# A change to a kernel

A Trainium2 kernel in raw Bass. Each change is traced through the code before it is run; then its result is given, and at the end why.

## The inputs

From the reference program:

~~~python
D_MODEL = 1024
BATCH = 1
SEQ = 256
DEPTH = 1
D_MIX = D_MODEL
D_POOL = D_MIX // 2
D_ATTN = D_MIX - D_POOL
POOL_WINDOWS = (2, 4, 8, 16)
N_POOL_GROUPS = len(POOL_WINDOWS)
POOL_GROUP_DIM = D_POOL // N_POOL_GROUPS
HEAD_DIM = 64
N_HEADS = D_ATTN // HEAD_DIM
DILATION_PAIRS = ((128, 1), (512, 4), (2048, 16))
Q_BLOCK = 128
D_PROJ_IN = D_POOL + 3 * D_ATTN
D_FF = 2816
N_MOD = 9
EPS = 1e-6
DEPTH_2 = 2
N_MIXERS = 2
N_HEADS_2 = D_MODEL // HEAD_DIM
MIX_WIDTH = N_HEADS_2 * HEAD_DIM
N_KV_A = max(1, N_HEADS_2 // 8)
N_KV_B = max(1, N_HEADS_2 // 4)
WINDOW = 128
MOBA_BLOCK = 256
MOBA_TOPK = 3
MOBA_Q_CHUNK = 16
ROPE_THETA = 10000.0
NORM_EPS = 1e-5
NEG = -1e30
N_LAYERS_A = (DEPTH_2 + 1) // 2
N_LAYERS_B = DEPTH_2 // 2
IN_A = 2 * MIX_WIDTH + 2 * N_KV_A * HEAD_DIM
IN_B = 2 * MIX_WIDTH + 2 * N_KV_B * HEAD_DIM
_drawn_inputs = setup_inputs
def setup_inputs(seed=0):
    out = dict(first_inputs(seed))
    for name, value in second_inputs(seed + 1).items():
        if name != "x":
            out[name + "_2"] = value
    return out
def setup_inputs(seed=0):
    import zlib
    import numpy as np
    out = dict(_drawn_inputs(seed))
    spreads = {}
    factors = {'b_ada': 2.69,
     'g_ffn1': 7.367,
     'g_mix': 4.872,
     'pool_scale': 5.284,
     'g_ffn2': 7.279,
     'norm_g_2': 8.0,
     'sinks_a_2': 5.317,
     'final_g_2': 2.943}
    for name, (base, spread) in spreads.items():
        noise = np.random.default_rng([zlib.crc32(name.encode()), seed]).standard_normal(out[name].shape)
        drawn = base * np.exp(spread * noise) if base else spread * noise
        out[name] = jnp.asarray(drawn.astype(out[name].dtype))
    for name, factor in factors.items():
        out[name] = (out[name] * factor).astype(out[name].dtype)
    return out
~~~

## The kernel

This version passes the check below. Parts that the changes do not touch are left out, as marked.

~~~python
from contextlib import ExitStack
import numpy as np
import concourse.bass as bass
from concourse import mybir
F32 = mybir.dt.float32
F32R = mybir.dt.float32r
ALU = mybir.AluOpType
ACT = mybir.ActivationFunctionType
AX_X = mybir.AxisListType.X
P = 128
S = 256
D = 1024
DC = D // P
F = 2816
UC = 256
UNIT = DC * UC
FB = F // UC
# ... lines 18 to 22 left out
MOD_UNITS = 9 * D // UC
MOD_START = 2 * D // UC
# ... lines 25 to 51 left out
MIX_NORM = {"pool": 1, "window": 4, "causal": 5}
def mixer_plan():
    u, p, r, h, g, y, z = 3 * FB, 0, 0, 0, 0, 0, 0
    mods = MOD_START
    plans = {}
    for name in ("pool", "window", "causal"):
# ... lines 58 to 66 stand in the diff
            for i in range(1, 4):
                order += [f"Q{i}", f"TPV{i - 1}", "ROTQ", f"Z{i}", f"SC{i}"]
            order += ["OUTA", "TPV3", "OUTB", "OUT1", "OUT2", "OUT3"]
        for what in order:
# ... lines 71 to 73 left out
            if kind in ("U", "K", "V", "KV", "Q", "Z", "W"):
                st.update(job=True, p=p, first=p == first_job)
# ... lines 76 to 86 left out
            elif kind in ("ROTK", "ROTQ"):
# ... lines 88 to 92 left out
            elif kind == "MOD":
                st["h"] = h
                mods = i + 2
            elif kind == "TPV":
# ... lines 97 to 99 left out
            elif kind in ("OUTA", "OUTB", "OUT"):
                st["u"] = u
                st["first_y"] = first_y
                if kind != "OUTA":
# ... lines 104 to 107 left out
        for st, after in zip(steps, steps[1:]):
            st["next"] = after
        if name == "pool":
            u += 3 * FB
        plans[name] = steps
# ... lines 113 to 127 stand in the diff
def build(nc, x, c, w_ada, b_ada, g_ffn1, w1_gate, w1_up, w1_down, g_mix, w_in, w_pool, pool_scale, w_out,
          g_ffn2, w2_gate, w2_up, w2_down, g_final, norm_g_2, w_in_a_2, sinks_a_2, w_in_b_2, w_out_2,
          final_g_2, shape_consts, out):
    with ExitStack() as ctx:
        def sb(name, shape, dt=F32):
            return ctx.enter_context(nc.sbuf_tensor(name, shape, dt))
        def sem(name):
            return ctx.enter_context(nc.semaphore(name))
        raw = sb("raw", [P, NS, UNIT])
# ... lines 137 to 143 stand in the diff
        sq = sb("sq", [P, 4, S])
        tn = sb("tn", [P, 4, S])
        std = sb("std", [P, S])
        rstd = sb("rstd", [P, S])
        xo = sb("xo", [P, 2, D])
# ... lines 149 to 169 left out
        gainT = sb("gainT", [P, 60])
        cT = sb("cT", [P, DC])
        mod = sb("mod", [P, 72])
# ... lines 173 to 179 stand in the diff
        nm = sb("nm", [P, 4, 2])
        den = sb("den", [P, 4, 2])
        esink = sb("esink", [P, 4, 2])
# ... lines 183 to 185 left out
        acc = [ctx.enter_context(nc.psum_tensor(f"acc{i}", [P, 512], F32)) for i in range(4)]
        sc = [ctx.enter_context(nc.psum_tensor(f"sc{i}", [P, 512], F32)) for i in range(2)]
        tp0 = ctx.enter_context(nc.psum_tensor("tp0", [P, 512], F32))
        stat = ctx.enter_context(nc.psum_tensor("stat", [P, 512], F32))
        tp = [tp0, acc[2]]
        rot_ps = acc[2]
# ... lines 192 to 197 stand in the diff
        ident = consts[:, C_IDENT:C_IDENT + P]
        rotation = consts[:, C_ROT:C_ROT + P]
        cos2 = consts[:, C_COS:C_COS + S].unsqueeze(1).to_broadcast([P, 2, S])
        sin2 = consts[:, C_SIN:C_SIN + S].unsqueeze(1).to_broadcast([P, 2, S])
# ... lines 202 to 204 left out
        start_slots = [ada[:, 0], ada[:, 1]] + [raw[:, n, :].rearrange("p (c n) -> p c n", c=DC) for n in (2, 0, 1)]
        c_mul = cT[:, :].unsqueeze(2).to_broadcast([P, DC, UC])
# ... lines 207 to 209 left out
        ffn_used = sem("ffn_used")
        consts_in = sem("consts_in")
# ... lines 212 to 217 stand in the diff
        ada_in = [sem(f"ada_in{s}") for s in range(2)]
        set_done = sem("set_done")
        rows_t = sem("rows_t")
        gains_done = sem("gains_done")
        c_done = sem("c_done")
        x_t = sem("x_t")
# ... lines 224 to 229 stand in the diff
        sq_done = sem("sq_done")
        sqs_done = sem("sqs_done")
# ... lines 232 to 279 left out
        in_w = {"pool": by_chunk(w_in[0]), "window": by_chunk(w_in_a_2[0]), "causal": by_chunk(w_in_b_2[0])}
        out_w = {"pool": by_chunk(w_out[0]), "window": by_chunk(w_out_2[0]), "causal": by_chunk(w_out_2[1])}
        first_col = {"pool": dict(U=0, Q=512, K=1024, V=1536), "window": dict(Q=0, KV=1024, Z=1280),
                     "causal": dict(Q=0, K=1024, V=1280, Z=1536)}
# ... lines 284 to 288 left out
        def head_place(mixer, local):
            kv = {"pool": local // 2, "window": local // 8, "causal": local // 4}[mixer]
            v = {"pool": local, "window": local // 8, "causal": local // 4}[mixer]
            return local % 2, kv, HD * v
        @block.sync
        def _(sp):
            def load_unit(u, view, add=0, reps=None):
                if u >= NS or reps is not None:
                    sp.wait_ge(lo_done, u - NS + 1 + (3 * reps if reps is not None else 0))
                sp.dma_start(raw[:, u % NS, :].rearrange("p (c n) -> p c n", c=view.shape[1]),
# ... lines 299 to 306 stand in the diff
            sp.dma_start(consts[:, 0:P], shape_consts[:, 0:P]).then_inc(consts_in, 16)
            sp.dma_start(rowsA, b_ada.rearrange("a (k p) -> (a k) p", p=P)).then_inc(rows_in, 16)
            sp.dma_start(xo[:, :, :], x[0].rearrange("(b p) n -> p b n", p=P)).then_inc(x_in, 16)
            for a in range(MOD_START):
                if a >= 5:
                    sp.wait_ge(macc_done, a - 4)
                sp.dma_start(start_slots[a % 5], w_ada_v[:, :, a * UC:(a + 1) * UC]).then_inc(ada0_in[a % 5], 16)
            sp.wait_ge(macc_done, 4)
            load_unit(0, ffn_w[0][0][:, :, 0:UC])
            sp.wait_ge(macc_done, 5)
            load_unit(1, ffn_w[0][1][:, :, 0:UC])
            sp.wait_ge(macc_done, 6)
            load_ada(8)
            sp.wait_ge(macc_done, MOD_START)
            for f in range(2):
                base = FFN_UNIT[f]
                gate, up, down = ffn_w[f]
                if f == 1:
                    load_unit(base, gate[:, :, 0:UC])
                    load_unit(base + 1, up[:, :, 0:UC])
                    load_ada(32)
                    load_ada(33)
                first = f == 0
                if first:
                    sp.dma_start(rows8(raw, 2), gate[:, :, UC:2 * UC]).then_inc(landed[2], 16)
# ... lines 332 to 339 stand in the diff
                        load_unit(u + 1, up[:, :, bass.ds(j * UC + UC, UC)], reps=j)
# ... lines 341 to 355 stand in the diff
                        n = st["i"] if st["kind"] != "OUTB" else 0
                        if st["kind"] in ("OUTB", "OUT"):
                            load_unit(st["u"], out_w[name][:, :, n * UC:(n + 1) * UC])
                        else:
                            at = first_col[name][st["kind"]] + n * UC
                            load_unit(st["u"], in_w[name][:, :, at:at + UC])
# ... lines 362 to 369 stand in the diff
                sp.dma_start(out[0].rearrange("(b p) n -> p b n", p=P)[:, :, j * UC:(j + 1) * UC],
                             xo[:, :, j * UC:(j + 1) * UC]).then_inc(out_sent, 16)
            sp.wait_ge(out_sent, 64)
        @block.gpsimd
        def _(pool):
            steps = [0]
            def link(ins):
# ... lines 377 to 386 stand in the diff
                    if m > 1:
                        pool.wait_ge(sqs_done, 3 * (k - 1) + m - 1)
                    first = sq[:, 0] if m == 1 else std[:, :]
                    nc.gpsimd.tensor_tensor(std[:, :], first, sq[:, m], ALU.add).then_inc(sqs_done, 1)
# ... lines 391 to 394 left out
            for a in range(MOD_START):
                if not by_act(a):
                    pool.wait_ge(ada0_in[a % 5], 16 * (a // 5 + 1))
                    nc.gpsimd.tensor_tensor(start_slots[a % 5], start_slots[a % 5], c_mul,
# ... lines 399 to 408 stand in the diff
                slope = 2.0 ** (-8.0 * (h + 1) / 8)
                link(nc.gpsimd.tensor_scalar(alibi[:, h % 2], consts[:, C_DIST:C_DIST + SW], -slope, None, ALU.mult))
                nc.gpsimd.tensor_tensor(alibi[:, h % 2], alibi[:, h % 2], consts[:, C_MULT:C_MULT + SW],
                                        ALU.add).then_inc(alibi_done, 1)
            def pooling(g):
                src = tmp[:, g]
                own = tmp[:, g, 8:8 + S]
                for i in range(g + 1):
                    to = pw[:, i % 2]
                    link(nc.gpsimd.tensor_tensor(to[:, 8:8 + S], src[:, 8:8 + S], src[:, 8 - 2 ** i:8 - 2 ** i + S],
                                                 ALU.add))
                    src = to
                win = src[:, 8:8 + S]
                link(nc.gpsimd.tensor_scalar(win, win, 1.0 / 2 ** (g + 1), None, ALU.mult))
                link(nc.gpsimd.tensor_tensor(win[:, 0:16], win[:, 0:16],
                                             consts[:, C_COUNT + 16 * g:C_COUNT + 16 * (g + 1)], ALU.mult))
# ... lines 425 to 431 stand in the diff
            bias(1)
            pool.wait_ge(hlo_done, FB)
            link(nc.gpsimd.memset(tmp[:, :, 0:8], 0.0))
            for st in PLANS["pool"]:
                if st["kind"] == "U":
                    pool.wait_ge(job_out, st["p"] + 1)
                    pooling(2 * st["i"])
                    pooling(2 * st["i"] + 1)
# ... lines 440 to 450 stand in the diff
        def _(act):
            def high(u, reps=None, by=None):
                if u >= UNITS:
                    return
                n = 16 * (u // NS + 1)
                act.wait_ge(landed[u % NS], n + 16 * reps if reps is not None else n)
                nc.scalar.activation(whi[:, u % NS], raw[:, u % NS], ACT.Copy).then_inc(hi_done, 1)
# ... lines 458 to 468 left out
            def deviation(k):
                act.wait_ge(ss_done, DC + 5 * k)
                eps = tiny[:, 0:1] if k <= 3 else tiny[:, 1:2]
                nc.scalar.activation(std[:, :], ss_ps, ACT.Sqrt, bias=eps, scale=1.0 / D).then_inc(std_done, 1)
# ... lines 473 to 477 left out
            def product(a):
                if a < MOD_START:
                    to = start_slots[a % 5]
                    act.wait_ge(ada0_in[a % 5], 16 * (a // 5 + 1))
                else:
                    to = ada[:, ADA_SLOT[a]]
                    act.wait_ge(ada_in[ADA_SLOT[a]], ada_landings(a))
                for ch in range(DC):
                    ins = nc.scalar.activation(to[:, ch], to[:, ch], ACT.Copy, scale=cT[:, ch:ch + 1])
                ins.then_inc(aprod_done, 1)
            def job(st):
# ... lines 489 to 494 left out
                elif kind == "K":
                    to = kd[:, 2 * i:2 * i + 2] if mixer == "pool" else kraw[:, :, :]
# ... lines 497 to 510 left out
                else:
                    if i:
                        act.wait_ge(ylo_done, st["y"])
                    for n in range(2):
                        ch = 48 + 2 * i + n
# ... lines 516 to 524 left out
            def duplicate(st):
                act.wait_ge(rope_done, st["r"] + 1)
                for half in range(2):
                    for src in range(2):
                        if st["mixer"] == "window":
                            to, of = kd[64 * half:64 * half + 64, src], kraw[64 * src:64 * src + 64, 0]
                        else:
                            to, of = kd[64 * half:64 * half + 64, src::2], kraw[64 * src:64 * src + 64, :]
# ... lines 533 to 559 left out
            def mixer(name):
                before = None
                for st in PLANS[name]:
# ... lines 563 to 567 left out
                    elif st["kind"] == "ROTK":
                        duplicate(st)
                    elif st["kind"] == "SC":
                        softmax(st)
                        if before["kind"] == "Z":
                            high(before["u"] + NS)
                    elif st["kind"] == "TPV":
                        early = before["kind"] == "Q"
                        outputs(st, early)
                        if early:
                            high(before["u"] + NS)
                    elif st["kind"] in ("OUTB", "OUT"):
                        j = st["i"]
                        if name == "causal":
# ... lines 582 to 585 left out
                            if j == 0:
                                load_sqrt(k)
                            squares(k, range(2 * j, 2 * j + 2))
# ... lines 589 to 596 stand in the diff
                base, n0 = FFN_UNIT[f], FB * f
                done = (FB * 3 - 1) * f
                def silu(i, reps=None):
                    add = reps if reps is not None else 0
                    if n0 + i > 0:
                        act.wait_ge(hid_done, n0 + i + add)
                    nc.scalar.activation(silu_g, sc[0][:, :].rearrange("p (b n) -> p b n", b=2),
                                         ACT.Silu).then_inc(silu_done, 1)
                def hidden_high(i, reps=None):
                    act.wait_ge(hid_done, n0 + i + 1 + (reps if reps is not None else 0))
                    nc.scalar.activation(hhi[:, :, :], hidden, ACT.Copy).then_inc(hhi_done, 1)
                act.wait_ge(ffn_used, done + 1)
                silu(0)
                high(base + 3)
# ... lines 611 to 626 stand in the diff
                rows = g.rearrange("a (k p) -> (a k) p", p=P)
                act.dma_start(rowsB[at:at + rows.shape[0], :], rows).then_inc(rows_in, 16)
            act.dma_start(rowsB[24:32, :], g_final.rearrange("(k p) -> k p", p=P)).then_inc(rows_in, 16)
            act.wait_ge(gains_done, 2)
            nc.scalar.activation(cT[:, :], gainT[:, 52:60], ACT.Silu).then_inc(c_done, 1)
# ... lines 632 to 635 left out
            product(1)
            deviation(0)
            product(3)
            product(5)
            product(7)
            high(0)
            norm_high(0)
            high(1)
            high(2)
# ... lines 645 to 647 left out
            high(FFN_UNIT[0] + 3 * FB + 2)
# ... lines 649 to 651 left out
            high(FFN_UNIT[1] + 2)
            ffn(1)
            deviation(3)
            high(FFN_UNIT[1] + 3 * FB + 2)
# ... lines 656 to 662 stand in the diff
            high(PLANS["causal"][0]["u"] + 2)
            mixer("causal")
            load_sqrt(7)
# ... lines 666 to 672 left out
            nc.scalar.activation(fst[:, 1], fst[:, 0], ACT.Sqrt, bias=tiny[:, 1:2], scale=1.0 / D).then_inc(fstd_done, 1)
        @block.vector
        def _(dve):
            steps = [0]
            def link(ins):
                steps[0] += 1
                ins.then_inc(dve_step, 1)
                dve.wait_ge(dve_step, steps[0])
            def low(u, reps=None):
                if u >= UNITS:
                    return
                dve.wait_ge(hi_done, u + 1 + (3 * reps if reps is not None else 0))
                nc.vector.tensor_tensor(wlo[:, u % NS], raw[:, u % NS], whi[:, u % NS].bitcast(F32),
                                        ALU.subtract).then_inc(lo_done, 1)
            def residual(k, chunks=range(DC)):
                for m in chunks:
# ... lines 689 to 693 left out
                    else:
                        gate = mod[:, 40 + m:41 + m] if k == 2 else gate_h[:, k // 2, m:m + 1]
                        ins = nc.vector.scalar_tensor_tensor(out=hT[:, m], in0=upd, scalar=gate, in1=hT[:, m],
                                                             op0=ALU.mult, op1=ALU.add)
                    ins.then_inc(res_done, 1)
            def inverse_deviation(k):
                dve.wait_ge(std_done, k + 1)
                link(nc.vector.reciprocal(rstd[:, :], std[:, :]))
            def normalise(k):
                if k > 0:
                    inverse_deviation(k)
                for m in range(DC + 1):
                    if m < DC:
                        if k == 3:
                            nc.vector.scalar_tensor_tensor(out=hT[:, m], in0=hT[:, m], scalar=norm_gain(k, m),
                                                           in1=rstd[:, :], op0=ALU.mult,
                                                           op1=ALU.mult).then_inc(res_done, 1)
# ... lines 711 to 713 left out
                        nc.vector.scalar_tensor_tensor(out=tn[:, m % 4], in0=hT[:, m], scalar=norm_gain(k, m),
                                                       in1=rstd[:, :], op0=ALU.mult, op1=ALU.mult).then_inc(t_done, 1)
                    if m > 0 and k != 3:
                        n = m - 1
                        dve.wait_ge(nhi_done, DC * tnum[k] + n + 1)
# ... lines 719 to 738 stand in the diff
            def coefficient(k):
                return nc.vector.scalar_tensor_tensor(
                    out=coefA[:, k], in0=mod[:, 24 * k + 8:24 * k + 16], scalar=1.0,
                    in1=gainT[:, gain_col[k]:gain_col[k] + 8], op0=ALU.add, op1=ALU.mult)
            def job(st):
# ... lines 744 to 748 left out
                elif st["kind"] == "Q" and st["next"]["kind"] in ("TPV", "ROTK") or st["next"]["kind"] == "SC":
# ... lines 750 to 752 left out
            def rope(st):
# ... lines 754 to 757 left out
                if one:
                    src, ps = kraw[:, 0], rot_ps[:, 0:S]
                    a, b, to, co, si = rope_c[:, 0], rope_s[:, 0], kraw[:, 0], cos1, sin1
                else:
                    src = kraw[:, :, :] if st["kind"] == "ROTK" else qraw[:, :, :]
                    ps = rot_ps[:, :].rearrange("p (b n) -> p b n", b=2)
                    a, b, co, si = rope_c, rope_s, cos2, sin2
                    to = kraw[:, :, :] if st["kind"] == "ROTK" else qT[:, :, :]
                nc.vector.tensor_tensor(a, src, co, ALU.mult).then_inc(dve_step, 1)
# ... lines 767 to 769 left out
                nc.vector.tensor_tensor(to, a, b, ALU.add).then_inc(rope_done, 1)
            def masked_max(st, n):
# ... lines 772 to 786 left out
                if st["mixer"] == "window":
                    head = st["local"] + n
                    nc.vector.tensor_scalar(nm[:, s], mx[:, s], sinks[:, head:head + 1], -1.0, ALU.max,
                                            ALU.mult).then_inc(nm_done, 1)
                else:
                    nc.vector.tensor_scalar(nm[:, s], mx[:, s], -1.0, None, ALU.mult).then_inc(nm_done, 1)
# ... lines 793 to 803 left out
            def outputs(st):
                for n in range(2):
# ... lines 806 to 815 left out
                    ch = y_chunk(st, n)
# ... lines 817 to 819 left out
            def mixer(name):
                before, query = None, None
                for st in PLANS[name]:
# ... lines 823 to 831 left out
                    elif kind == "SC":
# ... lines 833 to 843 left out
                    elif kind == "TPV":
# ... lines 845 to 847 left out
                    elif kind in ("OUTB", "OUT"):
                        if name != "causal":
                            residual(MIX_NORM[name] + 1, range(2 * st["i"], 2 * st["i"] + 2))
# ... lines 851 to 858 stand in the diff
            def gate(st):
                dve.wait_ge(job_out, st["p"] + 1)
                pair = acc[st["p"] % 2][:, :].rearrange("p (b n) -> p b n", b=2)
                nc.vector.scalar_tensor_tensor(out=sz[:, :, :], in0=sz[:, :, :], scalar=1.0, in1=pair, op0=ALU.add,
                                               op1=ALU.mult).then_inc(z_done, 1)
            def ffn(f):
                base, n0 = FFN_UNIT[f], FB * f
                done = (FB * 3 - 1) * f
                up_ps = sc[1][:, :].rearrange("p (b n) -> p b n", b=2)
                def hidden_product(i, reps=None):
                    add = reps if reps is not None else 0
                    dve.wait_ge(silu_done, n0 + i + 1 + add)
                    if n0 + i > 0:
                        dve.wait_ge(hlo_done, n0 + i + add)
                    nc.vector.tensor_tensor(hidden, silu_g, up_ps, ALU.mult).then_inc(hid_done, 1)
                def hidden_low(i, reps=None):
                    dve.wait_ge(hhi_done, n0 + i + 1 + (reps if reps is not None else 0))
                    nc.vector.tensor_tensor(hlo[:, :, :], hidden, hhi[:, :, :].bitcast(F32),
                                            ALU.subtract).then_inc(hlo_done, 1)
                low(base + 3)
                dve.wait_ge(ffn_used, done + 2)
                hidden_product(0)
# ... lines 881 to 887 stand in the diff
                        u = base + 2
                        low(u + 3, reps=j)
                        dve.wait_ge(ffn_used, 3 * j + (done + 4))
                        hidden_product(1, reps=j)
                        low(u + 4, reps=j)
                        hidden_low(1, reps=j)
# ... lines 894 to 907 stand in the diff
                    link(nc.vector.tensor_scalar(gate_h[:, 1], mod[:, 64:72], 0.5, None, ALU.mult))
                else:
                    dve.wait_ge(mod_done, 19)
                    link(nc.vector.tensor_scalar(gate_h[:, 0], mod[:, 16:24], 0.5, None, ALU.mult))
# ... lines 912 to 918 stand in the diff
            nc.vector.memset(tiny[:, 2:3], 0.0).then_inc(set_done, 1)
            dve.wait_ge(rows_t, 2)
# ... lines 921 to 926 left out
            for a in range(MOD_START):
                reduce_products(a)
                if a == 1:
                    inverse_deviation(0)
            mod_out(0, MOD_START)
            dve.wait_ge(mod_done, MOD_START)
            link(coefficient(0))
            normalise(0)
# ... lines 935 to 941 stand in the diff
            dve.wait_ge(tables_in, 16)
            mixer("pool")
            dve.wait_ge(mod_done, 32)
            link(coefficient(2))
            normalise(2)
            low(FFN_UNIT[1] + 2)
            ffn(1)
# ... lines 949 to 955 stand in the diff
            mixer("causal")
# ... lines 957 to 962 stand in the diff
                    ins = nc.vector.scalar_tensor_tensor(
                        out=xo[:, b, j * UC:(j + 1) * UC], in0=acc[j][:, b * S:(b + 1) * S],
                        scalar=fst[:, 2, b:b + 1], in1=fgain[:, j * UC:(j + 1) * UC], op0=ALU.mult, op1=ALU.mult)
                ins.then_inc(res_out, 1)
        @block.tensor
        def _(pe):
            mm = nc.tensor.matmul
            def split_product(to, stat_hi, stat_lo, mov_hi, mov_lo, first, last):
                mm(to, stat_hi, mov_hi, start=first, stop=False, skip_group_check=True)
                mm(to, stat_hi, mov_lo, start=False, stop=False, skip_group_check=True)
                return mm(to, stat_lo, mov_hi, start=False, stop=last, skip_group_check=True)
            def sum_squares(k, m, first, last=False):
                if m is None:
# ... lines 976 to 978 left out
                src = std[:, :] if m is None else sq[:, m % 4]
                mm(ss_ps, ones[:, :], src, start=first, stop=last).then_inc(ss_done, 1)
            def sums_within(k, n):
                if n == 6:
                    sum_squares(k, None, True)
                elif n == 7:
                    sum_squares(k, 4, False)
                    sum_squares(k, 5, False)
            def sums_after(k):
# ... lines 988 to 999 stand in the diff
                if k is not None:
                    order = [(m, ch) for ch in range(DC) for m in chunks]
                for m, ch in order:
                    if k is not None and m == 0:
                        pe.wait_ge(nlo_done, DC * tnum[k] + ch + 1)
                    at = slice(m * P, (m + 1) * P)
                    ins = split_product(bank[:, m * S:(m + 1) * S], hi[:, ch, at], lo[:, ch, at],
                                        nhi[:, ch], nlo[:, ch], ch == 0 and (k is None or m == 0), ch == DC - 1)
                return ins
            def project_rows(bank, slot, col, width, at0):
                hi, lo = rows8(whi, slot), rows8(wlo, slot)
                for b in range(2):
                    for ch in range(DC):
                        tok = slice(b * P, (b + 1) * P)
                        to = bank[:, at0 + b * width:at0 + (b + 1) * width]
                        w = slice(col, col + width)
                        mm(to, nhi[:, ch, tok], hi[:, ch, w], start=(ch == 0), stop=False, skip_group_check=True)
                        mm(to, nhi[:, ch, tok], lo[:, ch, w], start=False, stop=False, skip_group_check=True)
                        ins = mm(to, nlo[:, ch, tok], hi[:, ch, w], start=False, stop=(ch == DC - 1),
# ... lines 1019 to 1057 left out
            def rotate(st):
# ... lines 1059 to 1065 left out
                else:
                    src = kraw if st["kind"] == "ROTK" else qraw
                    mm(rot_ps[:, :], rotation, src[:, :, :].rearrange("p b n -> p (b n)"), start=True,
                       stop=True).then_inc(rot_done, 1)
            def scores(st, heads):
                if st["mixer"] == "pool":
                    pe.wait_ge(job_out, st["q"] + 1)
                    pe.wait_ge(mod_done, st["mods"])
# ... lines 1074 to 1076 left out
                for n in heads:
# ... lines 1078 to 1081 left out
                    part = slice(64 * half, 64 * half + 64)
# ... lines 1083 to 1093 left out
            def values(st, n):
# ... lines 1095 to 1099 left out
                part = slice(64 * half, 64 * half + 64)
                to = o_ps[n // 2]
# ... lines 1102 to 1117 left out
            def y_ready(st, ch):
                pe.wait_ge(ylo_done, st["first_y"] + (ch // 2 + 1 if ch < 4 else ch - 1)
# ... lines 1120 to 1129 left out
            def out_rows(st, j, b, chunks, last):
                hi, lo = rows8(whi, st["u"] % NS), rows8(wlo, st["u"] % NS)
                tok = slice(b * P, (b + 1) * P)
                to = acc[j][:, b * S:(b + 1) * S]
# ... lines 1134 to 1212 left out
            def ffn(f):
                base, n0, k = FFN_UNIT[f], FB * f, FFN_NORM[f]
                def gate(u, i, reps=None, norm=None):
                    add = reps if reps is not None else 0
                    pe.wait_ge(lo_done, u + 1 + 3 * add)
                    if n0 + i > 0:
                        pe.wait_ge(silu_done, n0 + i + add)
                    project(sc[0], u % NS, norm).then_inc(ffn_used, 1)
                def up(u, i, reps=None):
                    add = reps if reps is not None else 0
                    pe.wait_ge(lo_done, u + 1 + 3 * add)
                    if n0 + i > 0:
                        pe.wait_ge(hid_done, n0 + i + add)
                    project(sc[1], u % NS).then_inc(ffn_used, 1)
                def down(u, i, reps=None):
                    add = reps if reps is not None else 0
                    hi, lo = rows2(whi, u % NS), rows2(wlo, u % NS)
                    pe.wait_ge(lo_done, u + 1 + 3 * add)
                    pe.wait_ge(hlo_done, n0 + i + 1 + add)
# ... lines 1232 to 1237 left out
                gate(base, 0, norm=k)
                up(base + 1, 0)
                for bank in acc:
# ... lines 1241 to 1247 stand in the diff
                        for m, ins in down(base + 4, 0, reps=j):
                            if m == DC - 1:
                                ins.then_inc(ffn_used, 1)
# ... lines 1251 to 1257 stand in the diff
                    ins.then_inc(delta, 1)
                    if f == 0 and m == 5:
                        mod_sum(19, mod2_ps[:, 0:2])
                    if f == 1 and m == 1:
                        mod_sum(34, mod2_ps[:, 0:2])
                        mod_sum(35, mod2_ps[:, 2:4])
# ... lines 1264 to 1294 left out
def heads_before_rotations():
    done = 0
    for name in ("pool", "window", "causal"):
        for st in PLANS[name]:
            if st["kind"] == "TPV":
                done = st["h"] + 4
# ... lines 1301 to 1321 left out
~~~

## The check

Each version is built for the chip and then run in the instruction-level simulator with its race detector on. The run must end, and the outputs must be finite and agree with the reference within bounds. A version can fail by a data race, a semaphore race, a deadlock, NaN or inf, wrong values, a read of memory that it has not written, or a refusal by the build. The simulator fills memory that was never written with NaN and refuses most reads of bytes that still belong to an earlier tile. The race detector takes semaphore waits and drains, with what follows from them, as order. Queue order serves between TensorE's matmuls and transposes, except in the row-tile case below; on another engine it does not order a compute instruction's write after an earlier compute instruction's read, whatever the distance. It also counts as data races, when nothing orders them, two engines on one PSUM bank and 32-partition quadrant, reads included; two matmuls from different row tiles of one tiling mode into one bank and quadrant; and two Pool instructions in which different Q7 cores both read or both write the same 16 partitions, the cores being counted from each operand's start partition. A wait on an engine's compute instruction covers its earlier compute instructions. Most reads of SBUF or PSUM bytes last written under another tensor's name are refused, padding included.

## Change 1, to the kernel above

~~~diff
--- before.py
+++ after.py
@@ -58,9 +58,9 @@
         steps = []
         first_job, first_head, first_pair, first_y, first_rot = p, h, g, y, r
         if name == "pool":
-            order = ["U0", "MAC20", "U1", "K0", "MOD20", "MAC22", "K1", "V0", "MOD22", "MAC24", "Q0", "V1",
-                     "SC0", "W0", "W1", "MOD24", "MAC26", "Q1", "TPV0", "SC1", "OUTA", "MOD26", "TPV1", "MAC28",
-                     "OUTB", "OUT1", "MOD28", "MAC30", "OUT2", "MOD30", "OUT3"]
+            order = ["U0", "MAC24", "U1", "K0", "MOD24", "K1", "MAC26", "V0", "Q0", "MOD26", "V1", "SC0", "W0", "W1",
+                     "MAC28", "Q1", "TPV0", "SC1", "OUTA", "MOD28", "TPV1", "MAC30", "OUTB", "OUT1", "MOD30", "OUT2",
+                     "OUT3"]
         else:
             order = ["KV0", "Q0"] if name == "window" else ["K0", "V0", "Q0"]
             order += ["ROTK", "ROTQ", "Z0", "SC0"]
@@ -113,15 +113,23 @@
     assert u == 3 * FB + 12 + 3 * FB + 13 + 14
     return plans, u
 PLANS, UNITS = mixer_plan()
-ADA_SLOT = {a: 1 if 9 <= a < 20 else a % 2 for a in range(MOD_START, MOD_UNITS)}
+BY_POOL = (20, 21, 22, 23, 25, 27, 29, 31)
+BY_DVE = tuple(a for a in range(MOD_START, MOD_UNITS) if a not in BY_POOL)
+ADA_SLOT = {a: 0 if a in BY_POOL or a in (8, 32, 34) else 1 for a in range(MOD_START, MOD_UNITS)}
 def ada_landings(a):
     return 16 * sum(ADA_SLOT[n] == ADA_SLOT[a] for n in range(MOD_START, a + 1))
 def by_act(a):
-    return (a < MOD_START or 20 <= a < 32) and a % 2 == 1 or a == 22
+    return a % 2 == 1
 def products(a, act):
     return sum(by_act(n) == act for n in range(a + 1))
+def macc_slot(a):
+    if a < MOD_START:
+        return a % 2
+    if a in BY_POOL:
+        return 2 + BY_POOL.index(a) % 2
+    return 1 if 9 <= a < 20 else BY_DVE.index(a) % 2
 def slot_before(a):
-    return max([n for n in range(MOD_START, a) if ADA_SLOT[n] == ADA_SLOT[a]], default=-1) + 1
+    return max([n for n in range(MOD_START, a) if ADA_SLOT[n] == ADA_SLOT[a]], default=None)
 FFN_UNIT = (0, 3 * FB + 12)
 FFN_NORM = (0, 2)
 RESIDUAL = {1: 0, 2: 1, 3: 2, 5: 3}
@@ -137,7 +145,7 @@
         whi = sb("whi", [P, NS, UNIT], F32R)
         wlo = sb("wlo", [P, NS, UNIT], F32R)
         ada = sb("ada", [P, 2, DC, UC])
-        macc = sb("macc", [P, 2, UC])
+        macc = sb("macc", [P, 4, UC])
         hT = sb("hT", [P, DC, S])
         nhi = sb("nhi", [P, DC, S], F32R)
         nlo = sb("nlo", [P, DC, S], F32R)
@@ -173,7 +181,6 @@
         coefA = sb("coefA", [P, 3, DC])
         gate_h = sb("gate_h", [P, 2, DC])
         sinks = sb("sinks", [P, 16])
-        fgain = sb("fgain", [P, D])
         tiny = sb("tiny", [P, 4])
         junk = sb("junk", [P, 8])
         mx = sb("mx", [P, 4, 2])
@@ -192,6 +199,8 @@
         o_ps = [acc[3], stat]
         ss_ps = stat[:, 0:S]
         mod0_ps, mod1_ps, mod2_ps = sc[1][:, 0:16], stat[:, S:S + 4], sc[0][:, 0:4]
+        mod3_ps = stat[:, S + 8:S + 16]
+        fgain = ada[:, 0, 0:4, :].rearrange("p c n -> p (c n)")
         rope_c, rope_s = tn[:, 0:2], tn[:, 2:4]
         rowsA = kd[0:72, 0, 0:P]
         rowsB = kd[0:60, 1, 0:P]
@@ -212,6 +221,7 @@
         wpool_in = sem("wpool_in")
         tables_in = sem("tables_in")
         late_in = sem("late_in")
+        gain_in = sem("gain_in")
         rows_in = sem("rows_in")
         x_in = sem("x_in")
         ada0_in = [sem(f"ada0_in{s}") for s in range(5)]
@@ -224,6 +234,9 @@
         prod_done = sem("prod_done")
         aprod_done = sem("aprod_done")
         macc_done = sem("macc_done")
+        part_done = sem("part_done")
+        pmacc_done = sem("pmacc_done")
+        pmod_cols = sem("pmod_cols")
         mod_cols = sem("mod_cols")
         mod_done = sem("mod_done")
         res_done = sem("res_done")
@@ -299,8 +312,11 @@
                              view).then_inc(landed[u % NS], 16)
             def load_ada(a, reps=None):
                 col = a * UC if reps is None else reps * UC + a * UC
-                if slot_before(a):
-                    sp.wait_ge(macc_done, slot_before(a) + (reps if reps is not None else 0))
+                n = slot_before(a)
+                if n in BY_POOL:
+                    sp.wait_ge(pmacc_done, BY_POOL.index(n) + 1)
+                elif n is not None:
+                    sp.wait_ge(macc_done, MOD_START + BY_DVE.index(n) + 1 + (reps if reps is not None else 0))
                 sp.dma_start(ada[:, ADA_SLOT[a]], w_ada_v[:, :, bass.ds(col, UC)]).then_inc(ada_in[ADA_SLOT[a]], 16)
             sp.dma_start(rowsB[52:60, :], c.rearrange("a (k p) -> (a k) p", p=P)).then_inc(rows_in, 16)
             sp.dma_start(rowsB[0:8, :], g_ffn1.rearrange("a (k p) -> (a k) p", p=P)).then_inc(rows_in, 16)
@@ -332,8 +348,9 @@
                     load_ada(9)
                     load_unit(3, up[:, :, UC:2 * UC])
                     load_unit(4, down[:, 0:2, :])
+                    load_ada(20)
                     sp.dma_start(consts[:, P:C_END], shape_consts[:, P:C_END]).then_inc(tables_in, 16)
-                for start, end in ((1, FB - 1),) if first else ((0, 4), (4, FB - 1)):
+                for start, end in ((1, 3), (3, 5), (5, 7), (7, FB - 1)) if first else ((0, 4), (4, FB - 1)):
                     with sp.Fori(start, end) as j:
                         u = base + 2
                         load_unit(u, gate[:, :, bass.ds(j * UC + UC, UC)], reps=j)
@@ -341,15 +358,21 @@
                         load_unit(u + 2, down[:, bass.ds(j * 2, 2), :], reps=j)
                         if first:
                             load_ada(10, reps=j - 1)
+                    if first and end < FB - 1:
+                        load_ada(21 + (end - 3) // 2)
                     if end == 4:
                         load_ada(34)
                         load_ada(35)
                 load_unit(base + 32, down[:, 2 * (FB - 1):2 * FB, :])
                 if first:
                     sp.dma_start(wpool[:, :, :], w_pool[0].rearrange("g c d -> c g d")).then_inc(wpool_in, 16)
-                    ada_after = {3 * FB: (19,), 3 * FB + 1: (20,), 3 * FB + 2: (21,), 3 * FB + 5: (22, 23), 3 * FB + 7: (24, 25),
-                                 3 * FB + 9: (26, 27), 3 * FB + 10: (28, 29), 3 * FB + 11: (30, 31)}
+                    ada_after = {3 * FB: (19,), 3 * FB + 1: (24,), 3 * FB + 2: (25,), 3 * FB + 4: (26, 27),
+                                 3 * FB + 6: (28, 29), 3 * FB + 8: (30, 31)}
                 for name in ("pool",) if first else ("window", "causal"):
+                    if name == "causal":
+                        sp.wait_ge(macc_done, MOD_START + len(BY_DVE))
+                        sp.dma_start(fgain, final_g_2.rearrange("(a n) -> a n", a=1).to_broadcast([P, D])
+                                     ).then_inc(gain_in, 16)
                     for st in PLANS[name]:
                         if "u" not in st or st["kind"] == "OUTA":
                             continue
@@ -362,8 +385,6 @@
                         for a in ada_after.get(st["u"], ()):
                             load_ada(a)
                 if first:
-                    sp.dma_start(fgain[:, :], final_g_2.rearrange("(a n) -> a n", a=1).to_broadcast([P, D])
-                                 ).then_inc(late_in, 16)
                     sp.dma_start(sinks[:, :], sinks_a_2.to_broadcast([P, 16])).then_inc(late_in, 16)
             for j in range(4):
                 sp.wait_ge(res_out, j + 1)
@@ -377,10 +398,14 @@
                 steps[0] += 1
                 ins.then_inc(pool_step, 1)
                 pool.wait_ge(pool_step, steps[0])
-            def product(a, reps=None):
-                to = ada[:, ADA_SLOT[a]]
-                pool.wait_ge(ada_in[ADA_SLOT[a]], ada_landings(a) + (16 * reps if reps is not None else 0))
-                nc.gpsimd.tensor_tensor(to, to, c_mul, ALU.mult).then_inc(prod_done, 1)
+            def add_parts(a):
+                part, n = ada[:, ADA_SLOT[a]], BY_POOL.index(a)
+                pool.wait_ge(aprod_done, MOD_START // 2 + n + 1)
+                link(nc.gpsimd.tensor_tensor(part[:, 0:4], part[:, 0:4], part[:, 4:8], ALU.add))
+                link(nc.gpsimd.tensor_tensor(part[:, 0:2], part[:, 0:2], part[:, 2:4], ALU.add))
+                if n >= 2:
+                    pool.wait_ge(pmod_cols, n - 1)
+                nc.gpsimd.tensor_tensor(macc[:, 2 + n % 2], part[:, 0], part[:, 1], ALU.add).then_inc(pmacc_done, 1)
             def add_squares(k):
                 for m in range(1, 4):
                     pool.wait_ge(sq_done, DC * k + m + 1)
@@ -399,10 +424,8 @@
                                             ALU.mult).then_inc(prod_done, 1)
             pool.wait_ge(hi_done, 1)
             nc.gpsimd.tensor_tensor(wlo[:, 0], raw[:, 0], whi[:, 0].bitcast(F32), ALU.subtract).then_inc(lo_done, 1)
-            product(8)
-            product(9)
-            with pool.Fori(0, FB - 1) as j:
-                product(10, reps=j)
+            for a in (20, 21, 22, 23):
+                add_parts(a)
             def bias(h):
                 if h >= 2:
                     pool.wait_ge(sm_read, h - 1)
@@ -425,7 +448,6 @@
                 ins = nc.gpsimd.tensor_tensor(own, win, own, ALU.subtract)
                 ins.then_inc(pooled, 1)
                 pool.wait_ge(pooled, g + 1)
-            product(20)
             add_squares(1)
             pool.wait_ge(tables_in, 16)
             bias(0)
@@ -440,11 +462,9 @@
                 elif st["kind"] == "SC":
                     for h in range(max(2, 4 * st["i"]), 4 * st["i"] + 4):
                         bias(h)
-                elif st["kind"] == "MAC" and st["i"] > 20 and not by_act(st["i"]):
-                    product(st["i"])
+                elif st["kind"] == "MAC":
+                    add_parts(st["i"] + 1)
             add_squares(2)
-            for a in range(32, MOD_UNITS):
-                product(a)
             for k in range(3, 6):
                 add_squares(k)
         @block.scalar
@@ -589,8 +609,6 @@
                         if j < 3 or name == "causal":
                             high(st["u"] + NS)
                     elif st["kind"] == "MAC":
-                        if by_act(st["i"]):
-                            product(st["i"])
                         product(st["i"] + 1)
                     before = st
             def ffn(f):
@@ -611,16 +629,19 @@
                 act.wait_ge(ffn_used, done + 2)
                 high(base + 4)
                 hidden_high(0)
-                with act.Fori(0, FB - 1) as j:
-                    u = base + 2
-                    act.wait_ge(ffn_used, 3 * j + (done + 3))
-                    silu(1, reps=j)
-                    high(u + 3, reps=j)
-                    act.wait_ge(ffn_used, 3 * j + (done + 4))
-                    high(u + 4, reps=j)
-                    act.wait_ge(ffn_used, 3 * j + (done + 5))
-                    hidden_high(1, reps=j)
-                    high(u + 5, reps=j)
+                for start, end in ((0, 1), (1, 4), (4, 6), (6, 8), (8, FB - 1)) if f == 0 else ((0, FB - 1),):
+                    with act.Fori(start, end) as j:
+                        u = base + 2
+                        act.wait_ge(ffn_used, 3 * j + (done + 3))
+                        silu(1, reps=j)
+                        high(u + 3, reps=j)
+                        act.wait_ge(ffn_used, 3 * j + (done + 4))
+                        high(u + 4, reps=j)
+                        act.wait_ge(ffn_used, 3 * j + (done + 5))
+                        hidden_high(1, reps=j)
+                        high(u + 5, reps=j)
+                    if end < FB - 1:
+                        product({1: 20, 4: 21, 6: 22, 8: 23}[end])
                 load_sqrt(FFN_NORM[f] + 1)
                 squares(FFN_NORM[f] + 1)
             for at, g in ((8, g_mix), (16, g_ffn2), (32, norm_g_2), (48, pool_scale)):
@@ -656,7 +677,7 @@
             squares(4)
             deviation(4)
             norm_high(4)
-            act.wait_ge(late_in, 32)
+            act.wait_ge(late_in, 16)
             mixer("window")
             deviation(5)
             norm_high(5)
@@ -719,20 +740,42 @@
                         nc.vector.scalar_tensor_tensor(out=nlo[:, n], in0=tn[:, n % 4], scalar=norm_shift(k, n),
                                                        in1=nhi[:, n].bitcast(F32), op0=ALU.add,
                                                        op1=ALU.subtract).then_inc(nlo_done, 1)
-            def reduce_products(a, reps=None):
-                add = reps if reps is not None else 0
-                dve.wait_ge(aprod_done if by_act(a) else prod_done, products(a, by_act(a)) + add)
-                slot = a % 2 if a < MOD_START else ADA_SLOT[a]
-                last = max([n for n in range(a) if (n % 2 if n < MOD_START else ADA_SLOT[n]) == slot], default=-1)
-                if last >= 0:
-                    dve.wait_ge(mod_cols, last + 1 + add)
-                src = start_slots[a % 5] if a < MOD_START else ada[:, slot]
-                nc.vector.tensor_reduce(macc[:, slot], src.rearrange("p c n -> p n c"), AX_X,
+            def reduce_products(a):
+                dve.wait_ge(aprod_done if by_act(a) else prod_done, products(a, by_act(a)))
+                if a >= 2:
+                    dve.wait_ge(mod_cols, a - 1)
+                nc.vector.tensor_reduce(macc[:, a % 2], start_slots[a % 5].rearrange("p c n -> p n c"), AX_X,
                                         ALU.add).then_inc(macc_done, 1)
+            def multiply_add(a, reps=None):
+                n, add = BY_DVE.index(a), reps if reps is not None else 0
+                part, to = ada[:, ADA_SLOT[a]], macc[:, macc_slot(a)]
+                dve.wait_ge(ada_in[ADA_SLOT[a]], ada_landings(a) + 16 * add)
+                dve.wait_ge(mod_cols, MOD_START + n - 1 + (1 if reps is not None else 0) + add)
+                for ch in range(DC):
+                    if ch == 0:
+                        ins = nc.vector.tensor_scalar(to, part[:, ch], cT[:, ch:ch + 1], None, ALU.mult)
+                    else:
+                        dve.wait_ge(part_done, 7 * n + ch + 7 * add)
+                        ins = nc.vector.scalar_tensor_tensor(out=to, in0=part[:, ch], scalar=cT[:, ch:ch + 1], in1=to,
+                                                             op0=ALU.mult, op1=ALU.add)
+                    if ch < DC - 1:
+                        ins.then_inc(part_done, 1)
+                ins.then_inc(macc_done, 1)
             def mod_out(a, count=2, reps=None):
                 n = 2 * count
-                dve.wait_ge(mod_cols, a + count + (reps if reps is not None else 0))
-                ps = mod0_ps if a == 0 else (mod2_ps if 19 <= a < 32 and reps is None or a == 34 else mod1_ps)[:, 0:n]
+                if a == 20 or a in (24, 26, 28, 30):
+                    dve.wait_ge(pmod_cols, BY_POOL.index(a + count - 1) + 1)
+                if a >= MOD_START and a != 20:
+                    dve.wait_ge(mod_cols, MOD_START + BY_DVE.index(a if a < 32 else a + 1) + 1 +
+                                (reps if reps is not None else 0))
+                elif a == 0:
+                    dve.wait_ge(mod_cols, MOD_START)
+                if a == 0:
+                    ps = mod0_ps
+                elif a == 20:
+                    ps = mod3_ps
+                else:
+                    ps = (mod2_ps if 19 <= a < 32 and reps is None or a == 34 else mod1_ps)[:, 0:n]
                 at = 2 * a if reps is None else reps * 2 + 2 * a
                 nc.vector.tensor_tensor(mod[:, bass.ds(at, n)], ps, biasT[:, bass.ds(at, n)],
                                         ALU.add).then_inc(mod_done, count)
@@ -851,8 +894,7 @@
                         if st["i"] < 3 or name == "causal":
                             low(st["u"] + NS)
                     elif kind == "MAC":
-                        reduce_products(st["i"])
-                        reduce_products(st["i"] + 1)
+                        multiply_add(st["i"])
                     elif kind == "MOD":
                         mod_out(st["i"])
                     before = st
@@ -881,7 +923,7 @@
                 low(base + 4)
                 hidden_low(0)
                 if f == 0:
-                    reduce_products(9)
+                    multiply_add(9)
                     mod_out(8, 1)
                 for start, end in ((0, FB - 1),) if f == 0 else ((0, 2), (2, 6), (6, FB - 1)):
                     with dve.Fori(start, end) as j:
@@ -894,14 +936,14 @@
                         low(u + 5, reps=j)
                         if f == 0:
                             mod_out(9, 1, reps=j)
-                            reduce_products(10, reps=j)
+                            multiply_add(10, reps=j)
                     if end == 2:
-                        reduce_products(32)
-                        reduce_products(33)
+                        multiply_add(32)
+                        multiply_add(33)
                     elif end == 6:
                         mod_out(32)
-                        reduce_products(34)
-                        reduce_products(35)
+                        multiply_add(34)
+                        multiply_add(35)
                 if f == 1:
                     mod_out(34)
                     dve.wait_ge(mod_done, MOD_UNITS)
@@ -912,7 +954,8 @@
                 residual(FFN_NORM[f] + 1)
                 if f == 0:
                     mod_out(19, 1)
-                    dve.wait_ge(mod_done, 20)
+                    mod_out(20, 4)
+                    dve.wait_ge(mod_done, 24)
                     link(coefficient(1))
             nc.vector.memset(tiny[:, 0:1], EPS1)
             nc.vector.memset(tiny[:, 1:2], EPS2)
@@ -935,7 +978,7 @@
             dve.wait_ge(lo_done, 1)
             low(1)
             low(2)
-            reduce_products(8)
+            multiply_add(8)
             ffn(0)
             normalise(1)
             low(FFN_UNIT[0] + 3 * FB + 2)
@@ -949,7 +992,7 @@
             normalise(3)
             low(FFN_UNIT[1] + 3 * FB + 2)
             normalise(4)
-            dve.wait_ge(late_in, 32)
+            dve.wait_ge(late_in, 16)
             mixer("window")
             normalise(5)
             low(PLANS["causal"][0]["u"] + 2)
@@ -957,6 +1000,7 @@
             dve.wait_ge(fss_done, 4)
             nc.vector.tensor_reduce(fst[:, 0], fss[:, :, :], AX_X, ALU.add).then_inc(fsum_done, 1)
             dve.wait_ge(fstd_done, 1)
+            dve.wait_ge(gain_in, 16)
             link(nc.vector.reciprocal(fst[:, 2], fst[:, 1]))
             for j in range(4):
                 for b in range(2):
@@ -988,12 +1032,16 @@
                 sum_squares(k, 6, False)
                 sum_squares(k, 7, False, True)
             def mod_sum(a, to, reps=None):
-                pe.wait_ge(macc_done, a + 1 + (reps if reps is not None else 0))
-                slot = a % 2 if a < MOD_START else ADA_SLOT[a]
+                if a in BY_POOL:
+                    pe.wait_ge(pmacc_done, BY_POOL.index(a) + 1)
+                else:
+                    n = a if a < MOD_START else MOD_START + BY_DVE.index(a)
+                    pe.wait_ge(macc_done, n + 1 + (reps if reps is not None else 0))
+                slot = macc_slot(a)
                 for n in range(2):
                     ins = mm(to[:, n:n + 1], macc[:, slot, n * P:(n + 1) * P], ones[:, 0:1],
                              start=True, stop=True)
-                ins.then_inc(mod_cols, 1)
+                ins.then_inc(pmod_cols if a in BY_POOL else mod_cols, 1)
             def project(bank, slot, k=None, chunks=(0, 1)):
                 hi, lo = rows8(whi, slot), rows8(wlo, slot)
                 order = [(m, ch) for m in chunks for ch in range(DC)]
@@ -1241,7 +1289,7 @@
                     mm(bank[:, :], zero_r[:, 0:P], zero_r[:, :], start=True, stop=False, skip_group_check=True)
                 if f == 0:
                     mod_sum(8, mod1_ps[:, 0:2])
-                for start, end in ((0, FB - 1),) if f == 0 else ((0, 3), (3, FB - 1)):
+                for start, end in ((0, 3), (3, 6), (6, 8), (8, FB - 1)) if f == 0 else ((0, 3), (3, FB - 1)):
                     with pe.Fori(start, end) as j:
                         gate(base + 2, 1, reps=j)
                         up(base + 3, 1, reps=j)
@@ -1251,7 +1299,10 @@
                         if f == 0:
                             pe.wait_ge(mod_done, 9 + j)
                             mod_sum(9, mod1_ps[:, 0:2], reps=j)
-                    if end == 3:
+                    if f == 0:
+                        n = {3: 0, 6: 1, 8: 2, FB - 1: 3}[end]
+                        mod_sum(20 + n, mod3_ps[:, 2 * n:2 * n + 2])
+                    elif end == 3:
                         mod_sum(32, mod1_ps[:, 0:2])
                         mod_sum(33, mod1_ps[:, 2:4])
                 for m, ins in down(base + 32, FB - 1):
~~~

### Trace

**1. Hunks in order.**
- Pool plan: MAC24/26/28/30 with MOD24/26/28/30; MAC20/22 and MOD20/22 go.
- New tables `BY_POOL`, `BY_DVE`, `ADA_SLOT`, `by_act`, `macc_slot`, `slot_before`.
- `macc` grows from 2 to 4 slots; `fgain` becomes a view of `ada[:, 0, 0:4]`.
- New PSUM view `mod3_ps = stat[:, S + 8:S + 16]`; new semaphores `gain_in`, `part_done`, `pmacc_done`, `pmod_cols`.
- SP: `load_ada` waits, `load_ada(20)`, the loop cut at 3, 5, 7 with loads 21 to 23, new `ada_after`, a late `fgain` load; `late_in` drops to 16.
- Pool: `add_parts` replaces `product`.
- ACT: the ffn(0) loop is cut at 1, 4, 6, 8 with products 20 to 23; a MAC step does only `product(i + 1)`.
- DVE: `multiply_add` replaces reductions for units from 8; `mod_out` waits change; `mod_out(20, 4)` is added.
- PE: `mod_sum` picks `pmacc_done` or `macc_done`; the ffn(0) loop is cut at 3, 6, 8, 10 with `mod_sum(20 + n, mod3_ps[...])` after each piece.

**2. Numbering.** `MOD_START` = 8, `MOD_UNITS` = 36, `FB` = 11. `BY_DVE` is 8 to 19, 24, 26, 28, 30, 32 to 35: 20 entries, with 8 at 0, 19 at 11 and 35 at 19. Ada slot 0 takes 8, 20, 21, 22, 23, 25, 27, 29, 31, 32, 34; slot 1 takes 9 to 19, 24, 26, 28, 30, 33, 35. ACT's product order after the four start products is 20, 21, 22, 23, 25, 27, 29, 31, so `MOD_START // 2 + n + 1` = 5, 6, ... matches `aprod_done`.

**3. Can SP overwrite a live ada slot?** `load_ada(20)` has `slot_before` 8 and waits `macc_done` >= 9, which is `multiply_add(8)`'s last increment. `load_ada(21)` waits `pmacc_done` >= 1. In the loop, j = 1 loads unit 10 after `macc_done` >= 10; j = 9 loads 18 after 18, meaning unit 17 is done. Load 19 waits 19 and load 24 waits 20. Each covers the last reader of the slot.

**4. Do the new waits form a cycle in ffn(0)?** SP's load 21 comes after its j = 2 and needs `add_parts(20)`, hence ACT's product 20 after ACT j = 0, which needs SP's j = 1 units. Load 22, after SP j = 4, needs product 21 after ACT j = 3, whose units SP j = 4 supplied. Load 23, after SP j = 6, needs `add_parts(22)`: ACT past j = 5 and `pmod_cols` >= 1, set by PE after its j = 2. `add_parts(23)` needs `pmod_cols` >= 2, from PE after j = 5. PE's last `mod_sum(23)` needs product 23, after ACT j = 7. Every edge points backwards, so no cycle appears here.

**5. Does `multiply_add` order its own accumulation?** Unit 8 has n = 0: its first instruction waits `ada_in[0]` >= 16 and `mod_cols` >= 7, so macc[0], last read for start unit 6, is free. For ch = 1 the wait is `part_done` >= 1, up to 7 at ch = 7. Unit 9 then starts its waits at 8. In the loop at j = 0, unit 10 has n = 2: `mod_cols` >= 10 frees macc[1] from unit 9, and `part_done` runs 15 to 21. At j = 8, unit 18, `part_done` runs 71 to 77. The link is a semaphore for every dependent step, one of the cures that the Trainium skill's Vector engine page names for a same-engine read after write. This is sound.

**6. Are the Pool adds legal and ordered?** `add_parts` touches only `ada` and `macc`, both SBUF, with start partition 0 on every operand. Each of the first two adds goes through `link`, so the following add starts after a wait. macc[2] is rewritten for n = 2 only after `pmod_cols` >= 1, macc[3] for n = 3 after 2.

**7. Is the stat bank shared safely in ffn(0)?** `mod1_ps` is `stat[:, S:S + 4]` and `mod3_ps` is `stat[:, S + 8:S + 16]`: one 2 KiB bank, disjoint columns, both written with M = 128 outputs, thus all four quadrants. The PSUM page of the Trainium skill says that TensorE writing and VectorE reading one bank and quadrant collide even at disjoint columns, so ordering is needed by bank.

Who reads `mod1_ps`? DVE, every trip: `mod_out(9, 1, reps=j)`, with a wait of `mod_cols` >= 8 + 1 + 1 + j.

What does PE do? At the end of each trip: `pe.wait_ge(mod_done, 9 + j)` and `mod_sum(9, mod1_ps[:, 0:2], reps=j)`. First trip: `mod_done` >= 9 means `mod_out(8, 1)` has read the bank; then unit 9 is summed. At j = 1 it waits 10, so the read of unit 9 is over. At j = 2 it waits 11, covering unit 10, then sums unit 11 and raises `mod_cols` to 12.

The piece `(0, 3)` ends there. Next on PE is `n = 0` and `mod_sum(20 + n, mod3_ps[:, 2 * n:2 * n + 2])`. Its only wait is `pe.wait_ge(pmacc_done, BY_POOL.index(a) + 1)`, that is 1, followed by matmuls into `stat`. Meanwhile DVE's `mod_out(9, 1, reps=2)` is released by `mod_cols` >= 12 and reads `stat[:, S:S + 2]`; its completion raises `mod_done` to 12. PE does not wait for 12 until j = 3's own `mod_sum`, which comes after `mod_sum(20)`.

**8. Could `pmacc_done` >= 1 imply that DVE read?** Pool's `add_parts(20)` waits `aprod_done` >= 5, from ACT's product 20, issued after ACT's j = 0 trip and the landing of load 20, which waits `macc_done` >= 9. None of these depends on DVE's `mod_out` for unit 11, itself dependent on PE's j = 2 sum. So the chain cannot cover it. In the other direction, DVE's wait of 12 is met by unit 11's sum, which precedes `mod_sum(20)` on PE, so it says nothing about the later write. Neither access is ordered before the other.

**9. Do the later cuts repeat it?** After j = 5, `mod_sum(21)` waits `pmacc_done` >= 2, while DVE may be reading unit 14. After j = 7 unit 17's... the index is 9 + 7 = 16, so `mod_sum(22)` stands beside the read of unit 16. After j = 9, `mod_sum(23)` stands beside the read of unit 18. All four lack a `mod_done` wait.

**10. Remaining places.** `mod_out(20, 4)` waits `pmod_cols` >= 4 before reading `mod3_ps`. `fgain` is loaded after `macc_done` >= 28, past every DVE use of ada, and read after `gain_in` >= 16. Space: macc adds 2 KiB per partition and dropping the `fgain` tensor frees 4 KiB. Some plan and mixer lines are left out; they do not touch the ffn(0) pair.

**11. Weighing.** Slots, counts and the wait graph hold. The unordered pair of step 7 exists on every schedule, since no semaphore path joins the two accesses, and it is met early, at the first cut of ffn(0). The forecast is that the race detector will report a PSUM bank conflict on `stat` between PE's `mod_sum(20)` and DVE's `mod_out` for unit 11.

Verdict before the run: it fails with a data race (chance of passing: 5 in 100).

### Result

The version failed with a data race.

~~~text
PsumBankConflict: PSUM bank conflict (core 0): DVE READ(stat) and the earlier PE WRITE(stat) both use PSUM bank 7, partitions 0-31, and nothing orders them: the earlier instruction is PE instruction #584 and engine DVE is only synchronized with PE instructions through #582.
Prior Instruction I-3424 :  PE Matmult out=[dt.float32@stat_set+265:[[512, 128], [1, 1]]] in=[dt.float32@ones_set:[[128, 128], [1, 1]], dt.float32@macc_set+640:[[1024, 128], [1, 128]]] start_tensor_calc=True stop_tensor_calc=True tile_size=(128, 128) tile_position=(0, 0)  update:S[pmod_cols]++1
Current Instruction I-1823 : DVE TensorTensor out=[dt.float32@mod_set:R[DVE_tmp_1832][[72, 128], [1, 2]]] in=[dt.float32@stat_set+256:[[512, 128], [1, 2]], dt.float32@biasT_set:R[DVE_tmp_1830][[72, 128], [1, 2]]] op=AluOpType.add  update:S[mod_done]++1
~~~

## Trying a fix

Steps 7 to 9 found this: PE #584, `mod_sum(20)`, writes stat column 265, raising `pmod_cols`, while DVE's `mod_out(9, 1, reps=j)` reads column 256. The same slip stands at `mod_out(20, 4)`: `residual` before it releases square sums into `stat`, so both late reads move ahead.

~~~diff
--- before.py
+++ after.py
@@ -952,8 +952,8 @@
                     dve.wait_ge(mod_done, 19)
                     link(nc.vector.tensor_scalar(gate_h[:, 0], mod[:, 16:24], 0.5, None, ALU.mult))
+                    mod_out(19, 1)
+                    mod_out(20, 4)
                 residual(FFN_NORM[f] + 1)
                 if f == 0:
-                    mod_out(19, 1)
-                    mod_out(20, 4)
                     dve.wait_ge(mod_done, 24)
                     link(coefficient(1))
@@ -1302,4 +1302,5 @@
                     if f == 0:
                         n = {3: 0, 6: 1, 8: 2, FB - 1: 3}[end]
+                        pe.wait_ge(mod_done, 9 + end)
                         mod_sum(20 + n, mod3_ps[:, 2 * n:2 * n + 2])
                     elif end == 3:
~~~

The waits become 12, 15, 17 and 19, exactly the counts after DVE trips 2, 5, 7 and 9, whose inputs need nothing later from PE. Reading units 19 to 23 before `residual` orders them before the square sums through `res_done`; PE's sum 19 needs no residual. Counts keep their order. The remaining risk lies in left-out waits of the pool mixer and in faults not yet reached. Chance of passing: 80 in 100.

The patched version deadlocked.

~~~text
DeadlockException: Deadlock detected!
simulate(): machine quiescent with 23 timeline(s) still parked — deadlock:
  core 0 I-1038: parked on SemWait { wait: SyncWait { sync_type: semaphore, id: 100, ant_name: Some("landed0"), wait_mode: sem_ge_imm, wait_value: Some(240), wait_reg: None }, receive_overhead_ns: 8 }
  core 0 I-1040: parked on DeviceAcquire { device: Engine { engine: Activation, component: WAIT_STAGE }, role: OTHER, parts: DeviceParts { mask: 65535, mode: 0 } }
  core 0 I-1041: parked on DeviceAcquire { device: Engine { engine: Activation, component: WAIT_STAGE }, role: OTHER, parts: DeviceParts { mask: 65535, mode: 0 } }
  core 0 I-1043: parked on DeviceAcquire { device: Engine { engine: Activation, component: WAIT_STAGE }, role: OTHER, parts: DeviceParts { mask: 65535, mode: 0 } }
[cut]
~~~

### A second try, on top of the first

The bank conflict no longer shows; the run now gets as far as the deadlock it hid. ACT I-1038 wants `landed0` at 240 = 16 * 15, which `high` asks for unit 42, `OUT1`. V1 is unit 39, so ACT likely calls `high(39 + NS)` right after it, before MAC28. But the change's `3 * FB + 8: (30, 31)` makes SP load 30 and 31 after unit 41, before 42. Load 31 waits `pmacc_done` >= 7, unit 29's addition, which needs ACT's product 29 in MAC28, behind the parked `high(42)`. The SP side is cut from the message. Keeping the order needs loads 30 and 31 after unit 42: key `3 * FB + 9`. Recounted, 26/27 follow 37 and need only 36; 28/29 follow 39 and need only 39; both hold.

~~~diff
--- before.py
+++ after.py
@@ -368,5 +368,5 @@
                     sp.dma_start(wpool[:, :, :], w_pool[0].rearrange("g c d -> c g d")).then_inc(wpool_in, 16)
                     ada_after = {3 * FB: (19,), 3 * FB + 1: (24,), 3 * FB + 2: (25,), 3 * FB + 4: (26, 27),
-                                 3 * FB + 6: (28, 29), 3 * FB + 8: (30, 31)}
+                                 3 * FB + 6: (28, 29), 3 * FB + 9: (30, 31)}
                 for name in ("pool",) if first else ("window", "causal"):
                     if name == "causal":
~~~

Unit 42 then lands without MAC28, so ACT leaves `high(42)`, makes product 29 and frees load 31. Unit 43 is wanted only by the deferred `high(43)` in TPV0, after MAC28, and both loads precede MAC30. Load counts and slots stay the same. What may still fail lies in left-out PE lines of the pool mixer, or in a race that only a run past this point reaches. Chance of passing: 80 in 100.

The patched version passed the check.

The pass confirms the repair: PE now waits for DVE's read at each cut, and `3 * FB + 9` breaks the cycle. No chip ran it. Moving `mod_out(19, 1)` and `mod_out(20, 4)` was never tested alone. The first try's argument about `stat` reaches only `mod_out(20, 4)`, and its need rests on left-out `sum_squares` waits; `mod_out(19, 1)` reads `mod2_ps`, which lies in `sc[0]`, and moving it only keeps the two in order. `residual` now also waits for unit 19's sum. "Unit 43 is wanted only by" `high(43)` is false: `low(43)` and `OUT2` also use it, later.

## Why change 1 failed

The deciding rule is PSUM order by bank and quadrant, not by address; it comes from the check and the Trainium skill's PSUM page. Before the change, `mod_out(9, ...)` also read `stat`, but the loop's `mod_done` wait preceded each such sum, and the ffn(0) loop on PE was not cut. By that page, a chip is harmed whenever the two accesses overlap in time: `PSUM_COLLISION`, with mostly wrong data for the reader. No chip was run.

The second fault has its own rule: SP issues loads in program order, so a load that waits for a step holds back every unit behind it, and no engine that the step depends on may need such a unit before it has done its part of that step. The kernel before the change kept this. Its `MAC26` also stood between `V1` and `Q1`, and the loads that waited for it, 28 and 29, came after unit `3 * FB + 10`, one past the unit that ACT likely converts behind `V1`.

The trace in hindsight. Step 7 decided the first fault: the same first cut and the same released read. Step 8 rightly shut out `pmacc_done` as an indirect order. Step 9's three later cuts had the same missing wait; they were not seen failing, and the patched version guards all four.

Step 11 goes too far in saying that the wait graph holds, since step 4 followed only ffn(0). The first try's run deadlocked in the pool mixer, over the loads placed after `3 * FB + 8`. That `high` for `V1`'s unit plus `NS` stands before `MAC28` is still a reading of left-out lines, but the message and the pass with loads 30 and 31 moved both agree with it.

Step 10 checked that `mod_out(20, 4)` comes after its sums, not what PE may write to `stat` meanwhile. It stood after `residual`, whose results feed the square sums in that bank. Whether left-out waits ordered the two is not shown, and no run reported the pair.

The recount agrees with the trace: 20 entries in `BY_DVE`, `part_done` 15 to 21 at j = 0 and 71 to 77 at j = 8. The patched version's pass settles, for the simulator, the doubts of steps 3 to 6 on slots, cycles in ffn(0) and accumulation.

To carry over. When a change adds a TensorE write to spare columns of a PSUM bank, list every other engine's access to that bank in the quadrants written and find the semaphore that orders each against the new write, at loop exits as well as inside the loop. When it moves loads in an in-order queue, check that nothing needed to release a load waits for a unit queued behind it.
